# A change to a kernel

A Trainium2 kernel in raw Bass. Each change is traced through the code before it is run; then its result is given, and at the end why.

## The inputs

From the reference program:

~~~python
D_MODEL = 1024
BATCH = 1
SEQ = 256
DEPTH = 2
GRID_W = 64
CTX_LEN = 256
N_MIXERS = 2
EXPAND = 2
D_INNER = EXPAND * D_MODEL
HG_HEAD_DIM = 128
HG_HEADS = D_INNER // HG_HEAD_DIM
HG_CHUNK = 32
N_HG_LAYERS = (DEPTH + 1) // 2
MLA_NOPE_DIM = 128
MLA_ROPE_DIM = 64
MLA_V_DIM = 128
MLA_HEADS = D_INNER // MLA_V_DIM
MLA_Q_RANK = D_MODEL // 4
MLA_KV_RANK = D_MODEL // 8
MLA_SCALE = (MLA_NOPE_DIM + MLA_ROPE_DIM) ** -0.5
N_MLA_LAYERS = DEPTH // 2
ROPE_THETA = 10000.0
ROPE_AXIS_DIM = MLA_ROPE_DIM // 2
Q_BLOCK = 128
NORM_EPS = 1e-6
N_Q_HEADS = 8
N_KV_HEADS = 2
HEAD_DIM = 64
Q_PER_KV = N_Q_HEADS // N_KV_HEADS
ATTN_WIDTH = N_Q_HEADS * HEAD_DIM
KV_WIDTH = N_KV_HEADS * HEAD_DIM
WINDOW = 128
BLOCK = 128
ROPE_BASE = 10000.0
POOL_GROUPS = 4
POOL_GROUP_DIM = 64
POOL_WIDTH = POOL_GROUPS * POOL_GROUP_DIM
POOL_WINDOWS = (2, 4, 8, 16)
FOURIER_GROUPS = 4
FOURIER_GROUP_DIM = 64
FOURIER_WIDTH = FOURIER_GROUPS * FOURIER_GROUP_DIM
N_BRANCHES = 3
D_FF = 2816
def setup_inputs(seed=0):
    out = dict(first_inputs(seed))
    for name, value in second_inputs(seed + 1).items():
        if name != "x":
            out[name + "_2"] = value
    return out
def setup_inputs(seed=0):
    import zlib
    import numpy as np
    out = dict(_drawn_inputs(seed))
    spreads = {}
    factors = {'mla_qa_norm': 2.774,
     'ctx_2': 4.292,
     'norm_mix_2': 8.0,
     'norm_ffn_2': 8.0,
     'attn_sink_2': 8.0,
     'pool_scale_2': 8.0}
    for name, (base, spread) in spreads.items():
        noise = np.random.default_rng([zlib.crc32(name.encode()), seed]).standard_normal(out[name].shape)
        drawn = base * np.exp(spread * noise) if base else spread * noise
        out[name] = __import__('jax').numpy.asarray(drawn.astype(out[name].dtype))
    for name, factor in factors.items():
        out[name] = (out[name] * factor).astype(out[name].dtype)
    return out
~~~

## The kernel

This version passes the check below. Parts that the changes do not touch are left out, as marked.

~~~python
import concourse.bass as bass
from concourse import mybir
from contextlib import ExitStack, contextmanager
import numpy as np
D = 1024
KT = D // 128
CTX = 256
LAT = 256
T = CTX + LAT
NG = T // 128
EPS = 1e-6
HG_HEADS = 16
# ... lines 13 to 56 left out
class Ring:
# ... lines 58 to 62 left out
    def stage(self, name, slots, words, turns, parts):
        need = []
        for j in range(slots):
            lo, hi = j * words, (j + 1) * words
            need.append(max([n + 1 for a, b, s, n in self.last if (a < hi and lo < b) or s == j], default=0))
        self.stages[name] = dict(slots=slots, words=words, turns=turns, parts=parts, first=self.count,
                                 loads=list(self.loads), need=need)
        for j in range(slots):
            self.last.append((j * words, (j + 1) * words, j, self.count + slots * (turns - 1) + j))
            self.loads[j] += 16 * parts[j] * turns
        self.count += slots * turns
        if slots * words > self.WORDS:
            raise ValueError("the slots do not fit")
# ... lines 76 to 78 left out
    def wait_loaded(self, eng, name, j, turn):
        s = self.stages[name]
        eng.wait_ge(self.loaded[j], s["loads"][j] + 16 * s["parts"][j] * (turn + 1))
    def fill(self, sp, name, copies):
        s = self.stages[name]
        def turn_of(t, first):
            for j in range(s["slots"]):
                need = s["need"][j] if first else s["first"] + s["slots"] * (t - 1) + j + 1
                if not first or need:
                    wait_apart(sp, self.used, need)
                for dst, src in copies(j, t):
                    sp.dma_start(dst, src).then_inc(self.loaded[j], 16)
        turn_of(0, True)
        if s["turns"] > 1:
            with sp.Fori(1, s["turns"]) as t:
                turn_of(t, False)
def build(nc, w, const, out):
    F32, I32 = mybir.dt.float32, mybir.dt.int32
    ALU, ACT, AX = mybir.AluOpType, mybir.ActivationFunctionType, mybir.AxisListType.X
    V, S, PE = nc.vector, nc.scalar, nc.tensor
    ctx = ExitStack()
    with ctx:
# ... lines 101 to 104 left out
        ps = ctx.enter_context(nc.psum_tensor("ps", [128, 8, 512], F32))[:, :, :]
        STAT = 7
        def view(ap, *dims, at=0):
            return bass.AP(ap.tensor, ap.offset + at, [list(ap.ap[0])] + [list(d) for d in dims])
# ... lines 109 to 111 left out
        ident = sb("ident", 128)
        ones = {n: sb(f"ones{n}", 128) for n in (1024, 256, 128)}
        VEC = 520
        vecs = sb("vecs", VEC)
        COND, PRE, POST, MIX, FFN, FINAL, OG, QAG, KVG, PSC, ADAB, MODB, CONV = (
            0, 32, 48, 64, 80, 96, 104, 105, 107, 108, 112, 160, 256)
        sil = sb("sil", 32)
        mod_a = [sb(f"mod_a{i}", 48).rearrange("p (m c) -> p m c", c=2) for i in range(2)]
        mod_b = [sb(f"mod_b{i}", 96).rearrange("p (m c) -> p m c", c=2) for i in range(2)]
# ... lines 121 to 134 left out
        at = Place()
        x_in = at(4 * D).rearrange("p (g d) -> p g d", g=4)
        v_in = [at(128) for _ in range(6)]
        at = Place()
# ... lines 139 to 155 left out
        at = Place()
# ... lines 157 to 171 left out
        at = Place()
# ... lines 173 to 198 left out
        at = Place()
# ... lines 200 to 208 left out
        rows_kept, mod_turned, coef_ready = sem("rows_kept"), sem("mod_turned"), sem("coef_ready")
        sig_c, sil_ready = sem("sig_c"), sem("sil_ready")
        mod_summed, mod_ready = sem("mod_summed"), sem("mod_ready")
# ... lines 212 to 220 left out
        y_kept, x_added = sem("y_kept"), sem("x_added")
        mp_full, mp_act_kept, mp_dve_kept, rot_full, z_signed, z_kept = (
            sem("mp_full"), sem("mp_act_kept"), sem("mp_dve_kept"), sem("rot_full"), sem("z_signed"), sem("z_kept"))
        s_full, s_max, s_exp, p_ready, pt_full, pt_kept, pv_full, pv_kept = (
            sem("s_full"), sem("s_max"), sem("s_exp"), sem("p_ready"), sem("pt_full"), sem("pt_kept"), sem("pv_full"),
            sem("pv_kept"))
# ... lines 227 to 233 left out
        ring = Ring(ring_mem, loaded, strips_used)
        ring.stage("ada0", 6, 2048, 2, [1] * 6)
        ring.stage("hg_in", 5, 2048, PAIRS, [1] * 5)
        ring.stage("hg_out", 4, 2048, 2, [1] * 4)
        ring.stage("ada1", 6, 2048, 2, [1] * 6)
        ring.stage("mla_a", 2, 2048, 1, [1, 2])
        ring.stage("mla_z", 4, 2048, 2, [1] * 4)
# ... lines 241 to 248 stand in the diff
            ring.stage(f"down{l}", 4, FT * 128, 2, [1] * 4)
        NORMS = [("hg_pre", 8), ("hg_post", 8), ("mla_pre", 8), ("qa", 2), ("kva", 1), ("mla_post", 8),
                 ("mix0", 8), ("ffn0", 8), ("mix1", 8), ("ffn1", 8), ("final", 8)]
# ... lines 252 to 256 left out
        mod_turn = {"ada0": 0, "ada1": 2, "mod0": 4, "mod1": 8}
        h_end = {name: h_base[name] + 8 * p for name, p in HNORMS}
        def norm_scalar(act, name, src, sq, n, between=lambda: None):
            k_n = dict(NORMS)[name]
            for k in range(k_n):
                S.activation(sq(k), src(k), ACT.Square).then_inc(squared, 1)
# ... lines 263 to 266 left out
            S.activation(root[:, 0:n], ps[:, STAT, 0:n], ACT.Sqrt, bias=eps).then_inc(root_ready, 1)
# ... lines 268 to 278 left out
        def modulate_coef(st, scale, gain):
            V.scalar_tensor_tensor(coef, scale, 1.0, view(gain, (1, 8), (0, 2)), ALU.add, ALU.mult).then_inc(coef_ready, 1)
# ... lines 281 to 283 left out
        def rows_scalar(act, name, first, end):
            def turn(t):
                for g in range(3):
                    wait_strip(act, name, 2 * g + 1, t)
                    S.activation(mod_rows[0:2, g % 2 * 512:g % 2 * 512 + 512], ps[0:2, 3 + g, :], ACT.Copy).then_inc(rows_kept, 1)
            if end - first == 1:
                turn(first)
            else:
                with act.Fori(first, end) as t:
                    turn(t)
# ... lines 294 to 315 left out
        mod_rows = sb("mod_rows", 1024)
        raise_at = sb("raise_at", 10)
        K_c = mod_rows
        masks_i = masks.bitcast(I32).rearrange("p (l t) -> p l t", l=LEVELS)
        block = ctx.enter_context(nc.Block())
        wk = {n: w[n].rearrange("l (k p) n -> l p k n", p=128) for n in
              ("ada_w", "hg_w_in", "hg_w_out", "mla_w_in", "mla_w_qb", "mla_w_kvb", "mla_w_out", "w_mod_2", "w_in_2",
               "w_br_pool_2", "w_br_four_2", "w_out_2", "w_up_2", "w_down_2")}
        def strip(name, j, k):
            return ring.slot(name, j).rearrange("p (k n) -> p k n", k=k)
        HG_ORDER = (2, 3, 0, 4, 1)
        @block.sync
        def _(sp):
            sp.dma_start(x_in[:, 0:2, :], w["ctx"][0].rearrange("(g p) d -> p g d", p=128)).then_inc(x_loaded, 16)
            sp.dma_start(x_in[:, 2:4, :], w["x"][0].rearrange("(g p) d -> p g d", p=128)).then_inc(x_loaded, 16)
            ring.fill(sp, "ada0", lambda j, t: [(strip("ada0", j, 8), wk["ada_w"][0][:, :, bass.ds(t * 1536 + j * 256, 256)])])
            ring.fill(sp, "hg_in", lambda j, t: [(strip("hg_in", j, 8),
                      wk["hg_w_in"][0][:, :, bass.ds(t * 256 + HG_ORDER[j] * 2048, 256)])])
            ring.fill(sp, "hg_out", lambda j, t: [(strip("hg_out", j, 16), wk["hg_w_out"][0][:, :, bass.ds(t * 512 + j * 128, 128)])])
            ring.fill(sp, "ada1", lambda j, t: [(strip("ada1", j, 8), wk["ada_w"][1][:, :, bass.ds(t * 1536 + j * 256, 256)])])
            mw = wk["mla_w_in"][0]
            ring.fill(sp, "mla_a", lambda j, t: [(strip("mla_a", 0, 8), mw[:, :, 0:256])] if j == 0 else
                      [(strip("mla_a", 1, 8)[:, :, 0:192], mw[:, :, 256:448]),
                       (strip("mla_a", 1, 8)[:, :, 192:256], mw[:, :, 384:448])])
            ring.fill(sp, "mla_z", lambda j, t: [(strip("mla_z", j, 8), mw[:, :, bass.ds(t * 1024 + j * 256 + 448, 256)])])
            def mla_b(j, t):
# ... lines 342 to 345 left out
                for k in range(2):
                    src = wk["mla_w_qb"][0][:, k, bass.ds(pair * (2 * QB_W), 2 * QB_W)].rearrange("p (h c) -> p h c", h=2)
                    out_ += [(nope[:, k], src[:, :, 0:128]), (rope[:, k], src[:, :, 128:192])]
                return out_ + [(ring.slot("mla_b", j)[:, 768:1280], wk["mla_w_kvb"][0][:, 0, bass.ds(pair * (2 * KVB_W), 2 * KVB_W)])]
# ... lines 350 to 356 stand in the diff
                        return [(s, wk["w_in_2"][l][:, :, j * 256:j * 256 + 256])]
                    s = s.rearrange("p k (n h c) -> p k n h c", n=2, h=2)
# ... lines 359 to 364 stand in the diff
                    s = strip(f"merge{l}", 3, 8)
                    cols = bass.ds(t * 256, 256)
                    a = w["w_br_attn_2"][l].rearrange("(h j p) n -> h p j n", h=2, p=64)
                    return [(s[0:64, 0:4, :], a[0][:, :, cols]), (s[64:128, 0:4, :], a[1][:, :, cols]),
                            (s[:, 4:6, :], wk["w_br_pool_2"][l][:, :, cols]), (s[:, 6:8, :], wk["w_br_four_2"][l][:, :, cols])]
                ring.fill(sp, f"merge{l}", merge)
                ring.fill(sp, f"out{l}", lambda j, t: [(strip(f"out{l}", j, 8), wk["w_out_2"][l][:, :, j * 256:j * 256 + 256])])
                ring.fill(sp, f"up{l}", lambda j, t: [
                    (strip(f"up{l}", j, 8)[:, :, 0:128], wk["w_up_2"][l][:, :, bass.ds((t * 2 + j) * 128, 128)]),
                    (strip(f"up{l}", j, 8)[:, :, 128:256], wk["w_up_2"][l][:, :, bass.ds((t * 2 + j) * 128 + D_FF, 128)])])
                ring.fill(sp, f"down{l}", lambda j, t: [(strip(f"down{l}", j, FT), wk["w_down_2"][l][:, :, bass.ds(t * 512 + j * 128, 128)])])
            for g in range(4):
                sp.wait_ge(out_kept, g + 1)
            sp.dma_start(out[0].rearrange("(g p) d -> p g d", p=128), o_out).then_inc(out_stored, 16)
            sp.wait_ge(out_stored, 16)
        def wait_h(pe, name, k):
            pe.wait_ge(h_ready, h_base[name] + dict(HNORMS)[name] * (k + 1))
        def strip_used(mm):
            mm.then_inc(strips_used, 1)
        def comb(buf, h, u=None):
            n = (PC if u is None else 128) // (2 * h)
            return view(buf, (2 * h, n), (PC + h, 2), (1, h), at=0 if u is None else u * 128)
        def mods_tensor(pe, name, cond, first, end):
            def turned(g, t):
                pe.wait_ge(rows_kept, t * 3 + (mod_turn[name] * 3 + g + 1))
                for m in range(4):
                    col = t * 24 + (g * 8 + m * 2) if isinstance(t, int) else bass.ds(t * 24 + (g * 8 + m * 2), 2)
                    PE.matmul(ps[:, 6, col:col + 2] if isinstance(t, int) else ps[:, 6, col],
                              mod_rows[0:2, g % 2 * 512 + m * 128:g % 2 * 512 + m * 128 + 128], ident[0:2, 0:2],
                              start=True, stop=True).then_inc(mod_turned, 1)
            def turn(t):
                for j in range(6):
                    ring.wait_loaded(pe, name, j, t)
                    wj = strip(name, j, 8)
                    for k in range(8):
                        mm = PE.matmul(ps[0:2, 3 + j // 2, (j % 2) * 256:(j % 2) * 256 + 256], view(sil, (8, 2), at=cond + k), wj[:, k, :],
                                       start=k == 0, stop=k == 7)
                    strip_used(mm)
                    if j in (3, 5):
                        turned(j // 2 - 1, t)
                turned(2, t)
            if end - first == 1:
                turn(first)
            else:
                with pe.Fori(first, end) as t:
                    turn(t)
        def hg_project_tensor(pe, i, idx):
# ... lines 412 to 426 left out
            wj = strip("hg_in", j, 8)
# ... lines 428 to 526 left out
        def outer_tensor(pe, name, src, n, kts, freed, freed_base):
            def turn(t, reused):
                for j in range(4):
# ... lines 530 to 532 left out
                    wj = strip(name, j, kts)
# ... lines 534 to 539 left out
        def wait_strip(eng, name, j, t):
            s = ring.stages[name]
            eng.wait_ge(strips_used, t * s["slots"] + (s["first"] + j + 1))
        def mla_in_tensor(pe):
            ring.wait_loaded(pe, "mla_a", 0, 0)
            wj = strip("mla_a", 0, 8)
# ... lines 546 to 553 left out
            wj = strip("mla_a", 1, 8)
# ... lines 555 to 558 left out
            with pe.Fori(0, 2) as t:
                for j in range(4):
                    ring.wait_loaded(pe, "mla_z", j, t)
                    pe.wait_ge(z_kept, raised(t * 4 + j))
                    wj = strip("mla_z", j, 8)
# ... lines 564 to 625 left out
        def in_tensor(pe, l):
# ... lines 627 to 631 left out
            wj = strip(name, 0, 8)
            for k in range(8):
                wait_h(pe, f"mix{l}", k)
                mm = PE.matmul(ps[:, 0, :], wj[:, k, 0:128], hT[:, k, :], start=k == 0, stop=k == 7)
            mm.then_inc(in_full, 1)
            for g in range(NG):
                for k in range(8):
                    mm = PE.matmul(ps[:, 1, g * 128:g * 128 + 128], hT[:, k, g * 128:g * 128 + 128], wj[:, k, 128:256],
                                   start=k == 0, stop=k == 7)
            strip_used(mm)
            ring.wait_loaded(pe, name, 1, 0)
            for j in range(4):
                if j == 2:
                    ring.wait_loaded(pe, name, 2, 0)
                wj = strip(name, 1 + j // 2, 8)
                for k in range(8):
                    mm = PE.matmul(ps[:, 2 + j, 0:n], wj[:, k, (j % 2) * 128:(j % 2) * 128 + 128], hT[:, k, c0:T],
                                   start=k == 0, stop=k == 7)
                if j % 2:
                    strip_used(mm)
                else:
                    mm.then_inc(in_full, 1)
            for s, first_bank in ((3, 6), (4, 0)):
# ... lines 655 to 658 left out
                wj = strip(name, s, 8)
                for n_g, g in enumerate(groups):
                    for k in range(8):
                        mm = PE.matmul(ps[:, first_bank + n_g // 2, (n_g % 2) * 256:(n_g % 2) * 256 + 256],
                                       hT[:, k, g * 128:g * 128 + 128], wj[:, k, :], start=k == 0, stop=k == 7)
                    if n_g == 1 and l == 0:
                        mm.then_inc(in_full, 1)
# ... lines 666 to 671 stand in the diff
            nc_, nseq = 2 * len(groups), 2 - l
            combos = [(h2, g) for h2 in range(2) for g in groups]
            pe.wait_ge(in_act_kept, b["act"] + 5)
# ... lines 675 to 680 stand in the diff
                    h2, g = combos[c]
                    nk = CTX if g < 2 else T
                    if c >= 4:
# ... lines 684 to 686 left out
                scores(0)
                scores(1)
                for s in range(nc_ // 2):
# ... lines 690 to 695 stand in the diff
                        pe.wait_ge(p_ready, j * nc_ + (b["combo"] + c + 1))
                        pe.wait_ge(pt_kept, raised(j * nc_ + (b["combo"] + c - 1)))
                        for kg in range(kgs):
# ... lines 699 to 704 stand in the diff
                    g0 = g - g % 2
                    for kg in range(kgs):
# ... lines 707 to 712 stand in the diff
            pe.wait_ge(pv_kept, raised(b["pvk"] + 4))
            for gp in range(2):
                for s in seqs:
# ... lines 716 to 743 left out
        def merge_tensor(pe, l):
# ... lines 745 to 748 left out
            with pe.Fori(0, 4) as t:
                for m in range(2):
                    for j in range(3):
# ... lines 752 to 755 left out
                        wj = strip(name, j, 8)
# ... lines 757 to 762 left out
                    wj = strip(name, 3, 8)
# ... lines 764 to 775 left out
        def out_tensor(pe, l):
            n, c0 = T - CTX * l, CTX * l
            pe.wait_ge(y_ready, raised(8 * l + 8))
            for j in range(4):
                ring.wait_loaded(pe, f"out{l}", j, 0)
                wj = strip(f"out{l}", j, 8)
# ... lines 782 to 788 left out
        def up_tensor(pe, l):
            n, c0 = T - CTX * l, CTX * l
            name = f"up{l}"
            def turn(t, reused):
                for j in range(2):
# ... lines 794 to 796 left out
                    wj = strip(name, j, 8)
# ... lines 798 to 809 left out
        def _(pe):
# ... lines 811 to 819 left out
            for k in range(KT):
                if k >= 4:
                    pe.wait_ge(x_copied, k - 3)
                for g in range(NG):
                    mm = PE.transpose(ps[:, k % 4, g * 128:g * 128 + 128], x_in[:, g, k * 128:k * 128 + 128], ident)
# ... lines 825 to 827 left out
            mods_tensor(pe, "ada0", 0, 0, 1)
            norm_tensor(pe, "hg_pre", lambda k: hT[:, k, :], ones[1024], T)
            mods_tensor(pe, "ada0", 0, 1, 2)
# ... lines 831 to 841 left out
            pe.wait_ge(mod_ready, 1)
            mods_tensor(pe, "ada1", 0, 0, 1)
            norm_tensor(pe, "mla_pre", lambda k: hT[:, k, :], ones[1024], T)
            mods_tensor(pe, "ada1", 0, 1, 2)
# ... lines 846 to 849 left out
            for k in range(KT):
                for g in range(2):
                    mm = PE.transpose(ps[:, 4 + k // 2, (k % 2) * 256 + g * 128:(k % 2) * 256 + g * 128 + 128],
                                      ctx2_in[:, g, k * 128:k * 128 + 128], ident)
                if k % 2:
                    mm.then_inc(x_turned, 1)
            outer_tensor(pe, "mla_out", lambda k: ozm[:, k, :], LAT, 16, y_kept, 8)
            pe.wait_ge(x_copied, KT + 4)
# ... lines 858 to 869 stand in the diff
                merge_tensor(pe, l)
                out_tensor(pe, l)
                norm_tensor(pe, f"ffn{l}", lambda k: hT[:, k, 0:n], ones[1024], n)
                up_tensor(pe, l)
                pe.wait_ge(hid_ready, raised(FT * (l + 1)))
                outer_tensor(pe, f"down{l}", lambda k: hid[:, k, 0:n], n, FT, x_added, XB[f"down{l}"])
            norm_tensor(pe, "final", lambda k: hT[:, k, 0:LAT], ones[1024], LAT)
            pe.wait_ge(h_ready, FINAL_READY)
            for k in range(KT):
                for g in range(2):
                    mm = PE.transpose(ps[:, k // 2, (k % 2) * 256 + g * 128:(k % 2) * 256 + g * 128 + 128],
                                      hT[:, k, g * 128:g * 128 + 128], ident)
                if k % 2:
                    mm.then_inc(o_turned, 1)
        def hg_project_scalar(act, i, idx):
# ... lines 885 to 888 left out
            if idx < 4:
# ... lines 890 to 893 left out
                S.activation(f_st[:, d, m * T:m * T + T], bank, ACT.Sigmoid)
                S.activation(k_st[:, d, m * T:m * T + T], bank, ACT.Sigmoid, scale=-1.0).then_inc(act_freed, 1)
            elif idx < 8:
# ... lines 897 to 900 left out
                S.activation(sg[:, m, :], bank, ACT.Sigmoid).then_inc(sig_ready, 1)
            else:
                S.activation(v_st[:, 2 * m:2 * m + 2, :], bank, ACT.Copy).then_inc(act_freed, 1)
        def hg_keys_scalar(act, i, term):
# ... lines 905 to 909 left out
            S.activation(view(K_c, (2 * h, PC // (2 * h)), (h, 2), (1, h)), comb(Kw, h), ACT.Copy).then_inc(kc_ready, 1)
        def hg_turn_scalar(act, i):
            for n in range(4):
                act.wait_ge(kt_full, i * 4 + n + 1)
                d, half = divmod(n, 2)
                S.activation(kTw[:, d, half * 4:half * 4 + 4, :], ps[:, KTB[n % 2], :], ACT.Copy).then_inc(kt_free, 1)
        def hg_mean_scalar(act, i):
            for hd in range(2):
                act.wait_ge(o_full, raised(i * 2 + hd + 1))
                S.activation(o_sq[:, hd, :], ps[:, OB[hd], :], ACT.Square).then_inc(o_squared, 1)
            for hd in range(2):
                act.wait_ge(ms_full, i * 2 + hd + 1)
                S.activation(hg_root[hd], ps[:, MSB[hd], :], ACT.Sqrt, bias=eps).then_inc(rt_ready, 1)
        hg_root = (root, rstd)
        def y_scalar(act, name, n, base_):
            with act.Fori(0, 2) as t:
                for j in range(4):
                    wait_strip(act, name, j, t)
                    S.activation(view(hT, (1, n), at=t * (4 * T) + j * T), ps[:, j, 0:n], ACT.Copy).then_inc(y_kept, 1)
        def mla_scalar(act):
            with act.Fori(0, 2) as t:
                for j in range(4):
                    wait_strip(act, "mla_z", j, t)
                    act.wait_ge(z_kept, raised(t * 4 + j))
                    S.activation(sgm[:, j % 2, :], ps[:, 3 + j % 2, :], ACT.Sigmoid).then_inc(z_signed, 1)
# ... lines 935 to 937 left out
            with act.Fori(0, PAIRS // 2) as t:
                for j in range(2):
                    p = t * 2 + j
                    act.wait_ge(mp_full, p * 5 + 1)
                    S.activation(qn.rearrange("p h t -> p (h t)"), ps[:, 4, :], ACT.Copy).then_inc(mp_act_kept, 1)
                    for hd in range(2):
                        act.wait_ge(mp_full, p * 5 + 3 + hd)
                        S.activation(kn[:, hd, :], ps[:, hd, :], ACT.Copy).then_inc(mp_act_kept, 1)
                    for c in range(4):
                        act.wait_ge(s_max, p * 4 + c + 1)
                        S.activation(Pm[:, c, :], ps[:, c, :], ACT.Exp, scale=MLA_SCALE, bias=stm[:, c, 1:2],
                                     accum_out=stm[:, c, 2:3]).then_inc(s_exp, 1)
                    for c in range(4):
                        hd, qg = divmod(c, 2)
                        act.wait_ge(pt_full, p * 4 + c + 1)
                        S.activation(PTm[:, hd, :, qg * 128:qg * 128 + 128],
                                     ps[:, 4 + c % 2, :].rearrange("p (g q) -> p g q", g=NG), ACT.Copy).then_inc(pt_kept, 1)
        def in_scalar(act, l):
# ... lines 956 to 958 left out
            S.activation(kb, ps[:, 0, :], ACT.Copy).then_inc(in_act_kept, 1)
            for j in range(4):
# ... lines 961 to 964 left out
                S.activation(q_raw[:, j, 0:T - c0], ps[:, 2 + j, 0:T - c0], ACT.Copy).then_inc(in_act_kept, 1)
        def attend_scalar(act, l):
# ... lines 967 to 970 left out
            with act.Fori(0, 4) as j:
                def exp(c):
# ... lines 973 to 975 left out
                    S.activation(sc[:, c % 4, 0:nk], sc[:, c % 4, 0:nk], ACT.Exp, bias=stb[:, c % 4, 1:2],
                                 accum_out=stb[:, c % 4, 2:3])
                    S.activation(stb[:, c % 4, 3:4], sink[:, bass.ds(j + (l * 8 + h2 * 4), 1)], ACT.Exp,
                                 bias=stb[:, c % 4, 1:2]).then_inc(s_exp, 1)
                def keep(c):
                    h2, g = combos[c]
                    kgs = 2 if g < 2 else 4
                    act.wait_ge(pt_full, j * nc_ + (b["combo"] + c + 1))
                    if c % 2 == 0:
# ... lines 985 to 998 stand in the diff
            b = base(l)
            ns = 2 - l
            for gp in range(2):
                act.wait_ge(br_full, b["br"] + 2 + 2 * ns + gp + 1)
                S.activation(brT[:, 4 + gp, l * 256:T], ps[:, gp, l * 256:T], ACT.Identity,
                             scale=vecs[:, PSC + 2 * l + gp:PSC + 2 * l + gp + 1]).then_inc(br_act_kept, 1)
            for ct in range(2):
                act.wait_ge(br_full, b["br"] + 4 + 2 * ns + ns * (ct + 1))
                S.activation(brT[:, 6 + ct, l * 256:T], ps[:, 6 + ct, l * 256:T], ACT.Copy).then_inc(br_act_kept, 1)
        def merge_scalar(act, l):
            n = T - CTX * l
            with act.Fori(0, 4) as t:
                for m in range(2):
                    act.wait_ge(mg_read, raised(t * 2 + (m + 8 * l)))
                    for j in range(3):
                        wait_merge(act, l, t, m, j)
                        S.activation(gts[:, j, 0:n], ps[:, j, 0:n], ACT.Sigmoid).then_inc(gates_ready, 1)
        def up_scalar(act, l):
            n = T - CTX * l
            def tap(k, f, part):
                return vecs[:, bass.ds(f + (CONV + (l * 3 + k) * 44 + part * FT), 1)]
            with act.Fori(0, FT // 2) as t:
                for j in range(2):
# ... lines 1022 to 1025 left out
                    for part in range(2):
                        S.activation(acc[:, 2 * j + part, 0:n], ps[:, 2 * j + part, 0:n], ACT.Identity,
                                     scale=tap(1, f, part)).then_inc(tap_ready, 1)
                for j in range(2):
                    f = t * 2 + j
                    act.wait_ge(conv_ready, f + (FT * l + 1))
                    S.activation(sgf[:, j, 0:n], acc[:, 2 * j + 1, 0:n], ACT.Sigmoid).then_inc(sf_ready, 1)
        @block.scalar
        def _(act):
# ... lines 1035 to 1037 left out
            act.dma_start(sink, bass.AP(w["attn_sink_2"].tensor, 0, [[0, 128], [1, 16]])).then_inc(vec_loaded, 16)
            act.wait_ge(vec_ready, 1)
            S.activation(sil, vecs[:, 0:32], ACT.Sigmoid).then_inc(sig_c, 1)
            xcol = lambda k: xT[:, k, :]
            act.wait_ge(x_copied, KT)
            norm_scalar(act, "hg_pre", xcol, lambda k: hT[:, k, :], T, lambda: rows_scalar(act, "ada0", 0, 1))
            rows_scalar(act, "ada0", 1, 2)
# ... lines 1045 to 1063 left out
            rows_scalar(act, "ada1", 0, 1)
            act.wait_ge(x_added, 8)
            norm_scalar(act, "mla_pre", xcol, lambda k: hT[:, k, :], T)
            rows_scalar(act, "ada1", 1, 2)
            modulate_scalar(act, "mla_pre", mod_a[1], (0, 1))
            mla_scalar(act)
            y_scalar(act, "mla_out", LAT, 8)
            act.wait_ge(y_kept, 16)
# ... lines 1072 to 1082 stand in the diff
                branches_scalar(act, l)
                merge_scalar(act, l)
                act.wait_ge(x_added, 24 + 16 * l)
                norm_scalar(act, f"ffn{l}", lambda k: xT[:, k, c0:T], lambda k: hT[:, k, 0:n], n)
                modulate_scalar(act, f"ffn{l}", mod_b[l][:, 24:32, :], range(l, 2))
                up_scalar(act, l)
            act.wait_ge(x_added, 48)
            norm_scalar(act, "final", lambda k: xT[:, k, CTX:T], lambda k: hT[:, k, 0:LAT], LAT)
            for k in range(8):
                act.wait_ge(normed, sq_base["final"] + k + 1)
                S.activation(hT[:, k, 0:LAT], hT[:, k, 0:LAT], ACT.Identity, scale=vecs[:, FINAL + k:FINAL + k + 1]).then_inc(h_ready, 1)
        def hg_unpack_vector(dve, st, i):
# ... lines 1095 to 1099 left out
            V.tensor_tensor(view(Qw, (PC, 2), (1, PC)), view(q_st, (0, 2), (1, PC)), f_st, ALU.mult)
# ... lines 1101 to 1104 left out
            V.tensor_tensor(k_sum, k_st[:, 0, :], k_st[:, 1, :], ALU.add).then_inc(unpacked, 1)
        def hg_scores_vector(dve, st, i, term):
# ... lines 1107 to 1118 left out
            V.tensor_tensor(comb(Kw, h), comb(Kw, h), view(Tw, (2 * h, n), (-PC - h, 2), (0, h), at=PC + h), ALU.mult)
            dve.wait_ge(lv_full, i * 16 + 2 * term + 2)
            V.tensor_tensor(comb(Qw, h), comb(Qw, h), view(Tw, (2 * h, n), (PC - h, 2), (0, h), at=h), ALU.mult).then_inc(merged, 1)
            for b in range(2):
                mask = view(masks_i, (0, 4), (1, 128), at=(term - 1) * 128)
# ... lines 1124 to 1143 left out
        def hg_gate_vector(dve, i, idx):
# ... lines 1145 to 1152 left out
            else:
                V.tensor_tensor(view(oz, (1, T), at=(i * 2 + m) * T), bank, sg[:, m, :], ALU.mult).then_inc(dve_freed, 1)
        def hg_read_vector(dve, st, i):
            for hd in range(2):
# ... lines 1157 to 1160 left out
                V.scalar_tensor_tensor(zs, o_tmp[:, hd, :], vecs[:, OG:OG + 1], hg_root[hd], ALU.mult, ALU.mult).then_inc(o_ready, 1)
        def post_vector(dve, st, name, gate, gain, c0, n):
# ... lines 1163 to 1166 left out
            for k in range(8):
# ... lines 1168 to 1173 left out
                ins.then_inc(x_added, 1)
        def mod_vector(dve, name, turns, dst, bias):
            dve.wait_ge(mod_turned, (mod_turn[name] + turns) * 12)
            m = turns * 12
            V.tensor_tensor(dst, ps[:, 6, 0:2 * m].rearrange("p (m c) -> p m c", c=2), view(vecs, (1, m), (0, 2), at=bias),
                            ALU.add).then_inc(mod_ready, 1)
# ... lines 1180 to 1183 left out
        def mla_vector(dve, st):
# ... lines 1185 to 1199 left out
            V.scalar_tensor_tensor(kva, kva, vecs[:, KVG:KVG + 1], rstd, ALU.mult, ALU.mult).then_inc(normed, 1)
# ... lines 1201 to 1239 left out
        def attend_vector(dve, st, l):
# ... lines 1241 to 1245 left out
            with st.loop(0, 4, 1 + 4 * nc_) as j:
                dve.wait_ge(rot_full, j + (b["rot"] + 2))
                raw = view(q_raw, (1, LAT), at=j * T + lat0)
                V.tensor_tensor(q_rot, ps[:, 0, 0:LAT], sinb, ALU.mult)
                if l == 0:
                    V.tensor_copy(qj[:, 0:CTX], view(q_raw, (1, CTX), at=j * T))
                st.link(V.tensor_tensor(qj[:, CTX:T], raw, cosb, ALU.mult))
                V.tensor_tensor(qj[:, CTX:T], qj[:, CTX:T], q_rot, ALU.add).then_inc(qj_ready, 1)
                def top(c):
# ... lines 1255 to 1262 left out
                    else:
                        st.link(V.scalar_tensor_tensor(x, ps[:, 2 + c % 4, 0:nk], ATT_SCALE, amask[:, g - 2, :], ALU.mult, ALU.add))
                    st.link(V.reduce_max(stb[:, c % 4, 0:1], x, AX))
                    V.tensor_scalar(stb[:, c % 4, 1:2], stb[:, c % 4, 0:1], sink[:, bass.ds(j + (l * 8 + h2 * 4), 1)], -1.0,
                                    ALU.max, ALU.mult).then_inc(s_max, 1)
                def norm(c):
# ... lines 1269 to 1271 left out
                    st.link(V.tensor_tensor(stb[:, c % 4, 4:5], stb[:, c % 4, 2:3], stb[:, c % 4, 3:4], ALU.add))
# ... lines 1273 to 1276 left out
                for s in range(nc_ // 2):
                    if 2 * s + 2 < nc_:
                        top(2 * s + 2)
# ... lines 1280 to 1285 stand in the diff
            for gp in range(2):
                dve.wait_ge(br_full, b["br"] + gp + 1)
                V.tensor_copy(pooled[:, gp, l * 256:T], ps[:, gp, l * 256:T]).then_inc(br_dve_kept, 1)
            for n in range(2 * ns):
# ... lines 1290 to 1293 left out
        def merge_vector(dve, st, l):
            n, c0 = T - CTX * l, CTX * l
            with st.loop(0, 4, 2) as t:
                for m in range(2):
# ... lines 1298 to 1305 left out
                    st.link(V.tensor_tensor(brg[:, 0, 0:n], brg[:, 0, 0:n], brg[:, 1, 0:n], ALU.add))
                    V.tensor_tensor(view(yT, (1, n), at=M * T + c0), brg[:, 0, 0:n], brg[:, 2, 0:n], ALU.add).then_inc(y_ready, 1)
        def add_gated(k, bank, gate, l):
            for c in range(l, 2):
                cols = view(xT, (1, 256), at=k * T + c * 256)
                ins = V.scalar_tensor_tensor(cols, ps[:, bank, (c - l) * 256:(c - l) * 256 + 256],
                                             gate(k, c), cols, ALU.mult, ALU.add)
            ins.then_inc(x_added, 1)
        def out_vector(dve, l):
            for j in range(4):
                for m in range(2):
# ... lines 1317 to 1321 left out
                    add_gated(k, k, lambda k, c: mod_b[l][:, 16 + k, c:c + 1], l)
        def up_vector(dve, st, l):
            n, ns = T - CTX * l, 2 - l
            def tap(k, f, part):
                return vecs[:, bass.ds(f + (CONV + (l * 3 + k) * 44 + part * FT), 1)]
            with st.loop(0, FT // 2, 4) as t:
# ... lines 1328 to 1340 left out
                for j in range(2):
# ... lines 1342 to 1344 left out
                    V.tensor_tensor(view(hid, (1, n), at=f * T), acc[:, 2 * j, 0:n], sgf[:, j, 0:n], ALU.mult).then_inc(hid_ready, 1)
# ... lines 1346 to 1351 left out
        def _(dve):
# ... lines 1353 to 1363 left out
            V.tensor_copy(vecs[:, 432:520], ps[:, 7, 0:88]).then_inc(vec_ready, 1)
            dve.wait_ge(sig_c, 1)
            V.tensor_tensor(sil, sil, vecs[:, 0:32], ALU.mult).then_inc(sil_ready, 1)
# ... lines 1367 to 1372 left out
            mod_vector(dve, "ada0", 2, mod_a[0], ADAB)
            dve.wait_ge(mod_ready, 1)
            modulate_coef(st, mod_a[0][:, 8:16, :], vecs[:, PRE:PRE + 8])
# ... lines 1376 to 1392 left out
            post_vector(dve, st, "hg_post", mod_a[0][:, 16:24, :], vecs[:, POST:POST + 8], 0, T)
            norm_vector(dve, st, "mla_pre", T)
            normed_vector("mla_pre", xcol, 0, T)
            mod_vector(dve, "ada1", 2, mod_a[1], ADAB + 24)
            dve.wait_ge(mod_ready, 2)
            dve.wait_ge(x_added, 8)
            modulate_coef(st, mod_a[1][:, 8:16, :], vecs[:, PRE + 8:PRE + 16])
            mla_vector(dve, st)
            for n in range(4):
                dve.wait_ge(x_turned, KT + n + 1)
                V.tensor_copy(xT[:, 2 * n:2 * n + 2, 0:CTX], ps[:, 4 + n, :].rearrange("p (k t) -> p k t", k=2)).then_inc(x_copied, 1)
            dve.wait_ge(h_ready, h_end["mla_pre"])
# ... lines 1405 to 1416 stand in the diff
                merge_vector(dve, st, l)
                out_vector(dve, l)
                dve.wait_ge(h_ready, h_end[f"mix{l}"])
                modulate_coef(st, mod_b[l][:, 32:40, :], vecs[:, FFN + 8 * l:FFN + 8 * l + 8])
# ... lines 1421 to 1438 left out
        def _(pool):
            pool.dma_start(ident, const["ident"]).then_inc(tab_loaded, 16)
# ... lines 1441 to 1525 left out
~~~

## The check

Each version is built for the chip and then run in the instruction-level simulator with its race detector on. The run must end, and the outputs must be finite and agree with the reference within bounds. A version can fail by a data race, a semaphore race, a deadlock, NaN or inf, wrong values, a read of memory that it has not written, or a refusal by the build. The simulator fills memory that was never written with NaN and refuses most reads of bytes that still belong to an earlier tile.

## Change 1, to the kernel above

~~~diff
--- before.py
+++ after.py
@@ -241,8 +241,11 @@
         ring.stage("mla_b", 2, 1280, PAIRS // 2, [5, 5])
         ring.stage("mla_out", 4, 2048, 2, [1] * 4)
         for l in range(2):
-            ring.stage(f"mod{l}", 6, 2048, 4, [1] * 6)
+            if l == 0:
+                ring.stage("mod0", 6, 2048, 4, [1] * 6)
             ring.stage(f"in{l}", 5, 2048, 1, [1, 4, 4, 1, 1])
+            if l == 0:
+                ring.stage("mod1", 6, 2048, 4, [1] * 6)
             ring.stage(f"merge{l}", 4, 2048, 4, [1, 1, 1, 4])
             ring.stage(f"out{l}", 4, 2048, 1, [1] * 4)
             ring.stage(f"up{l}", 2, 2048, FT // 2, [2] * 2)
@@ -350,7 +353,8 @@
             ring.fill(sp, "mla_b", mla_b)
             ring.fill(sp, "mla_out", lambda j, t: [(strip("mla_out", j, 16), wk["mla_w_out"][0][:, :, bass.ds(t * 512 + j * 128, 128)])])
             for l in range(2):
-                ring.fill(sp, f"mod{l}", lambda j, t: [(strip(f"mod{l}", j, 8), wk["w_mod_2"][l][:, :, bass.ds(t * 1536 + j * 256, 256)])])
+                if l == 0:
+                    ring.fill(sp, "mod0", lambda j, t: [(strip("mod0", j, 8), wk["w_mod_2"][0][:, :, bass.ds(t * 1536 + j * 256, 256)])])
                 def w_in(j, t):
                     s = strip(f"in{l}", j, 8)
                     if j not in (1, 2):
@@ -359,6 +363,8 @@
                     return [(s[:, :, n, h, :], wk["w_in_2"][l][:, :, 256 + h * 256 + j * 128 - 128 + n * 64:][:, :, 0:64])
                             for n in range(2) for h in range(2)]
                 ring.fill(sp, f"in{l}", w_in)
+                if l == 0:
+                    ring.fill(sp, "mod1", lambda j, t: [(strip("mod1", j, 8), wk["w_mod_2"][1][:, :, bass.ds(t * 1536 + j * 256, 256)])])
                 def merge(j, t):
                     if j < 3:
                         return [(strip(f"merge{l}", j, 8), wk["w_in_2"][l][:, :, bass.ds(t * 256 + (1280 + j * 1024), 256)])]
@@ -666,6 +672,20 @@
                 strip_used(mm)
             pe.wait_ge(in_act_kept, b["act"] + 2)
             PE.matmul(ps[:, 2, 0:LAT], rotb, kb[:, CTX:T], start=True, stop=True).then_inc(rot_full, 1)
+        def side_turned(pe, j, n):
+            pe.wait_ge(rows_kept, j * 6 + (mod_turn["mod1"] * 3 + n + 1))
+            for m in range(2):
+                PE.matmul(ps[:, 0, n * 4 + m * 2:n * 4 + m * 2 + 2], mod_rows[0:2, n % 2 * 512 + m * 128:n % 2 * 512 + m * 128 + 128],
+                          ident[0:2, 0:2], start=True, stop=True).then_inc(mod_turned, 1)
+        def side_tensor(pe, j, n):
+            if n:
+                side_turned(pe, j, n - 1)
+            ring.wait_loaded(pe, "mod1", n, j)
+            wj = strip("mod1", n, 8)
+            for k in range(8):
+                mm = PE.matmul(ps[0:2, 0, 256:512], view(sil, (8, 2), at=16 + k), wj[:, k, :], start=k == 0, stop=k == 7)
+            strip_used(mm)
+        SIDE_OF = ((0, 1), (2, None), (3, 4), (5, None))
         def attend_tensor(pe, l):
             b = base(l)
             groups = range(2 * l, NG)
@@ -675,6 +695,8 @@
             pe.wait_ge(in_dve_kept, b["dve"] + 5 - 2 * l)
             pe.wait_ge(qj_ready, b["qj"] + 1)
             with pe.Fori(0, 4) as j:
+                if l == 0:
+                    pe.wait_ge(mod_ready, j + 3)
                 PE.matmul(ps[:, 0, 0:LAT], rotb, q_raw[:, j, LAT * (1 - l):LAT * (1 - l) + LAT], start=True, stop=True).then_inc(rot_full, 1)
                 pe.wait_ge(qj_ready, j + (b["qj"] + 2))
                 def scores(c):
@@ -690,6 +712,8 @@
                     if 2 * s + 2 < nc_:
                         scores(2 * s + 2)
                         scores(2 * s + 3)
+                    if l == 0:
+                        side_tensor(pe, j, SIDE_OF[s][0])
                     for c in (2 * s, 2 * s + 1):
                         h2, g = combos[c]
                         kgs = 2 if g < 2 else 4
@@ -699,6 +723,8 @@
                             mm = PE.transpose(ps[:, (6, 1)[c % 2], kg * 128:kg * 128 + 128],
                                               sc[:, c % 4, kg * 128:kg * 128 + 128], ident)
                         mm.then_inc(pt_full, 1)
+                    if l == 0 and SIDE_OF[s][1] is not None:
+                        side_tensor(pe, j, SIDE_OF[s][1])
                     if s == 0:
                         pe.wait_ge(pv_kept, raised(j + b["pvk"]))
                     pe.wait_ge(pt_kept, raised(j * nc_ + (b["combo"] + 2 * s + 2)))
@@ -707,6 +733,10 @@
                         mm = PE.matmul(ps[h2 * 64:h2 * 64 + 64, 7, g0 * 128:g0 * 128 + 256], vb[:, kg, h2 * 64:h2 * 64 + 64],
                                        PTb[:, kg, :], start=kg == 0, stop=kg == kgs - 1)
                     mm.then_inc(pv_full, 1)
+                if l == 0:
+                    side_turned(pe, j, 5)
+            if l == 0:
+                pe.wait_ge(mod_ready, 7)
         def branches_tensor(pe, l):
             b = base(l)
             seqs = range(l, 2)
@@ -858,12 +888,12 @@
             norm_tensor(pe, "mla_post", lambda k: ozm[:, k, :], ones[1024], LAT)
             for l in range(2):
                 n, c0 = T - CTX * l, CTX * l
-                pe.wait_ge(mod_ready, 2 + l)
-                if l == 1:
-                    pe.wait_ge(x_added, 32)
-                mods_tensor(pe, f"mod{l}", 16, 0, 1)
+                if l == 0:
+                    pe.wait_ge(mod_ready, 2)
+                    mods_tensor(pe, "mod0", 16, 0, 1)
                 norm_tensor(pe, f"mix{l}", lambda k: hT[:, k, :], ones[1024], T)
-                mods_tensor(pe, f"mod{l}", 16, 1, 4)
+                if l == 0:
+                    mods_tensor(pe, "mod0", 16, 1, 4)
                 in_tensor(pe, l)
                 attend_tensor(pe, l)
                 branches_tensor(pe, l)
@@ -985,14 +1015,21 @@
                         act.wait_ge(pv_full, j * (nc_ // 2) + (b["pv"] + c // 2))
                     S.activation(PTb[:, 0:kgs, (g % 2) * 128:(g % 2) * 128 + 128],
                                  ps[:, (6, 1)[c % 2], 0:kgs * 128].rearrange("p (g q) -> p g q", g=kgs), ACT.Copy).then_inc(pt_kept, 1)
+                def side(n):
+                    wait_strip(act, "mod1", n, j)
+                    S.activation(mod_rows[0:2, n % 2 * 512:n % 2 * 512 + 256], ps[0:2, 0, 256:512], ACT.Copy).then_inc(rows_kept, 1)
                 exp(0)
                 exp(1)
                 for s in range(nc_ // 2):
                     if 2 * s + 2 < nc_:
                         exp(2 * s + 2)
                         exp(2 * s + 3)
+                    if l == 0:
+                        side(SIDE_OF[s][0])
                     keep(2 * s)
                     keep(2 * s + 1)
+                    if l == 0 and SIDE_OF[s][1] is not None:
+                        side(SIDE_OF[s][1])
                 act.wait_ge(pv_full, j * (nc_ // 2) + (b["pv"] + nc_ // 2))
                 S.activation(view(brT, (1, T - CTX * l), at=j * T + CTX * l), ps[:, 7, CTX * l:T], ACT.Copy).then_inc(pv_kept, 1)
         def branches_scalar(act, l):
@@ -1072,11 +1109,13 @@
             norm_scalar(act, "mla_post", lambda k: hT[:, k, 0:LAT], lambda k: ozm[:, k, :], LAT)
             for l in range(2):
                 n, c0 = T - CTX * l, CTX * l
-                rows_scalar(act, f"mod{l}", 0, 1)
+                if l == 0:
+                    rows_scalar(act, "mod0", 0, 1)
                 act.wait_ge(x_added, 16 + 16 * l)
                 act.wait_ge(x_copied, KT + 4)
                 norm_scalar(act, f"mix{l}", xcol, lambda k: hT[:, k, :], T)
-                rows_scalar(act, f"mod{l}", 1, 4)
+                if l == 0:
+                    rows_scalar(act, "mod0", 1, 4)
                 modulate_scalar(act, f"mix{l}", mod_b[l][:, 0:8, :], (0, 1))
                 in_scalar(act, l)
                 attend_scalar(act, l)
@@ -1280,6 +1319,10 @@
                         top(2 * s + 3)
                     norm(2 * s)
                     norm(2 * s + 1)
+                if l == 0:
+                    dve.wait_ge(mod_turned, j * 12 + (mod_turn["mod1"] * 12 + 12))
+                    V.tensor_tensor(view(mod_b[1], (2, 12), (1, 2), at=j * 24), ps[:, 0, 0:24].rearrange("p (m c) -> p m c", c=2),
+                                    view(vecs, (1, 12), (0, 2), at=j * 12 + MODB + 48), ALU.add).then_inc(mod_ready, 1)
         def branches_vector(dve, l):
             b = base(l)
             ns = 2 - l
@@ -1405,12 +1448,18 @@
             post_vector(dve, st, "mla_post", mod_a[1][:, 16:24, :], vecs[:, POST + 8:POST + 16], CTX, LAT)
             for l in range(2):
                 n, c0 = T - CTX * l, CTX * l
+                def mix_coef():
+                    dve.wait_ge(x_added, 16 + 16 * l)
+                    modulate_coef(st, mod_b[l][:, 8:16, :], vecs[:, MIX + 8 * l:MIX + 8 * l + 8])
+                if l == 1:
+                    dve.wait_ge(mod_ready, 7)
+                    mix_coef()
                 norm_vector(dve, st, f"mix{l}", T)
                 normed_vector(f"mix{l}", xcol, 0, T)
-                mod_vector(dve, f"mod{l}", 4, mod_b[l], MODB + 48 * l)
-                dve.wait_ge(mod_ready, 3 + l)
-                dve.wait_ge(x_added, 16 + 16 * l)
-                modulate_coef(st, mod_b[l][:, 8:16, :], vecs[:, MIX + 8 * l:MIX + 8 * l + 8])
+                if l == 0:
+                    mod_vector(dve, "mod0", 4, mod_b[0], MODB)
+                    dve.wait_ge(mod_ready, 3)
+                    mix_coef()
                 in_vector(dve, st, l)
                 attend_vector(dve, st, l)
                 branches_vector(dve, l)
~~~

### Trace

1. The diff in order:
   - Ring stages: `mod1` (6 slots, 4 turns) moves between `in0` and `merge0`.
   - Sync queue: the `mod1` fill moves to the same place.
   - PE helpers: `side_turned`, `side_tensor` and `SIDE_OF`, using bank 0, `mod_rows`, `rows_kept`, `mod_turned` and `strips_used`.
   - `attend_tensor`, l = 0: waits on `mod_ready`, side calls at each s, and `side_turned(5)` at the trip end.
   - PE main: `mods_tensor` for mod1 goes, with the waits `mod_ready` 3 and `x_added` 32.
   - ACT: `side(n)` inside the loop; `rows_scalar` for mod1 goes.
   - DVE: an add from bank 0 into `mod_b[1]` each trip.
   - DVE main: for l = 1, `mix_coef` comes before the norm.

2. Ring. Stage order and fill order are both mod0, in0, mod1, merge0. PE consumes in that order too: `in_tensor(0)`, side work in `attend_tensor(0)`, then `merge_tensor(0)`. `need`, `first` and `loads` are computed from stage order. Slot 5 is absent from in0; its `need` comes from mod0's last turn through `s == j`. In later turns the fill waits for `first + 6*(t-1) + j + 1`, slot j's previous use. Four trips of strips 0..5 give 24 uses, equal to slots times turns. Counts agree.

3. `strips_used` on ACT: `wait_strip(act, "mod1", n, j)` waits for `6j + first + n + 1`. Trip 0, n=0: first+1; trip 2, n=3: first+16; trip 3, n=5: first+24. PE raises it once per strip in order n=0..5. Are all six called? With l=0, `nc_` is 8, s runs 0..3, and `SIDE_OF` gives 0,1 / 2 / 3,4 / 5. Yes.

4. `rows_kept`: earlier stages give 3 per turn over 8 turns, so 24. `side_turned` waits for `6j + 24 + n + 1`: 25 first, 40 for trip 2 n=3, 48 last. ACT adds six per trip. `mod_turned`: 12 per turn over 8 turns is 96; the side adds 2 per n, 12 per trip. DVE waits for 108, 132 at j=2, 144 at j=3. Both match.

5. `mod_ready`: ada0 makes 1, ada1 makes 2, mod0 makes 3, the trips make 4..7. PE at the top of trip j waits for j+3: 3, 4, 5, 6. After the loop it waits for 7. Each wait names the previous trip's add, and only DVE increments it. No different increment can meet a wait.

6. Bank 0, trip start. The rot matmul writes columns 0:256 and DVE reads them into `q_rot`. Could the first side matmul, or `side_turned` at columns 0:24, collide with that read? PE waits `qj_ready` at `j + b + 2`, raised by the DVE add that consumes `q_rot`, before any score or side work. The read is finished.

7. Bank 0 against ACT. ACT reads `ps[0:2, 0, 256:512]` after strip n's last matmul. The next PE write to bank 0 is `side_turned(n)`, which first waits for that copy's `rows_kept`; the next strip comes after it. Between them PE writes score banks 2..5, transpose banks 6 and 1, and PV bank 7. The Trainium skill's PSUM page treats any two engines in one bank and quadrant as a collision, disjoint columns included, but here the wait separates them.

8. Bank 0 against DVE's final add. DVE waits for all 12 turned matmuls, the last behind ACT's sixth copy. PE's next bank-0 write, the rot matmul or a branch matmul, waits for the add's `mod_ready`. This holds for trip 0, trip 2 and the exit at 7.

9. Accumulation bits. Each strip is eight consecutive matmuls with start on k=0, and no other bank-0 matmul lies between them. Turned matmuls use start alone. The PSUM page says start clears bits, not data, so the earlier columns survive. DVE reads columns 0:24 and six n with two m of two columns write exactly 24.

10. `mod_rows` reuse: ACT writes half `n%2` for n after strip n is used. PE put `side_turned(n-1)` before strip n, so turned(n-2), the last reader of that half, is earlier still. PE matmuls complete in program order by the TensorE page. At the trip crossing, side(0) of j+1 follows turned(5) of j. For mod0's last turned, the first mod1 strip is later. Only 256 columns are written and only m=0,1 are read: nothing stale is read.

11. Values. Strip n covers columns `1536j + 256n`, the 128-blocks `12j + 2n + m`. Destination `j*24` with step 2 is block 12j; bias is `MODB + 48 + 12j`, ending at 256 = CONV. `sil` at 16+k is the old cond. The add has one PSUM input, one SBUF input and an SBUF output, which is legal.

12. Deadlock question, trip by trip. PE s=0: scores 2,3; strip 0; transposes 0,1; turned(0) and strip 1; PV. ACT s=0: exp 2,3; side 0; keep 0,1; side 1. turned(0) needs side 0, which follows exps whose scores are already issued. PE s=1 turned(1) needs side 1, which precedes exp 4. s=2: turned(2) needs side 2, in ACT's s=1 before the keeps; turned(3) needs side 3, after exp 6,7, whose scores PE issued first. s=3: turned(4) needs side 4, after keep 4,5, whose transposes are issued. The end needs side 5, before keep 6. The printed `keep` waits only for an earlier pair's PV. DVE's wait comes after its norms, which feed the transposes. The slot waits in `scores` and `top` are left out, but the diff does not reorder those calls. No cycle shows.

13. Removed PE waits for l = 1. Can `norm_tensor("mix1")` run ahead of down0? ACT still waits `x_added` 32 before squaring, and `norm_tensor` consumes those squares. `in_tensor` follows `wait_h`, and h follows DVE work after x_added 32. Bank 6's old mod1 sums no longer exist.

14. `coef` is now written before the mix1 norm. Could ACT still read it for ffn0? `x_added` 32 needs down0, hence `hid`, hence the up matmuls reading ffn0's h, made by those ACT reads. The chain closes it. The `coef_ready` order is unchanged: mix0, ffn0, mix1. The coefficient read of `mod_b[1]` waits for `mod_ready` 7; ACT's shift read stands behind `modulate_scalar`'s wait, whose lines are left out, though coef_ready's order carries it.

15. `st.loop(0, 4, 1 + 4*nc_)` counts links; the new add calls no `st.link`, so the count stands. No new buffer is allocated.

16. Weighing: no fault found. The riskiest access is bank 0 shared among three engines, closed by `pe.wait_ge(rows_kept, ...)` within a trip and `pe.wait_ge(mod_ready, j + 3)` between trips. The forecast is a pass, with remaining risk in the left-out waits.

Verdict before the run: it passes the check (chance of passing: 86 in 100).

### Result

The version passed the check.

## Why change 1 passed

A near version failed with a data race:

~~~text
PsumBankConflict: PSUM bank conflict (core 0): PE WRITE(ps) and the earlier DVE READ(ps) both use PSUM bank 0, partitions 0-31, and nothing orders them: the earlier instruction is DVE instruction #1033 and engine PE is only synchronized with DVE instructions through #1032.
Prior Instruction I-6599 : DVE TensorTensor out=[dt.float32@mod_b1_set:R[DVE_tmp_6610][[96, 128], [1, 24]]] in=[dt.float32@ps_set:[[4096, 128], [1, 24]], dt.float32@vecs_set:R[DVE_tmp_6604][[520, 128], [1, 12], [0, 2]]] op=AluOpType.add  update:S[mod_ready]++1
[cut]
~~~

From that version to this one:

~~~diff
--- before.py
+++ after.py
@@ -736,4 +736,6 @@
                 if l == 0:
                     side_turned(pe, j, 5)
+            if l == 0:
+                pe.wait_ge(mod_ready, 7)
         def branches_tensor(pe, l):
             b = base(l)
~~~

The weak place is PSUM bank 0 when `attend_tensor` for l = 0 ends. In each trip DVE's last act is the add that reads `ps[:, 0, 0:24]` into `mod_b[1]`. Inside the loop, `pe.wait_ge(mod_ready, j + 3)` holds PE's next bank-0 write. At j = 1, 2, 3 it asks for 4, 5, 6, the adds of trips 0, 1, 2; at j = 0 it asks for mod0's value, 3. No wait in the loop covers trip 3's add, which raises 7. Only `pe.wait_ge(mod_ready, 7)` after the loop does. The next wait, on `pv_kept`, is raised by ACT and says nothing of DVE's add.

The near version differs in that wait alone. Its message names the DVE add into `mod_b1` (I-6599, `update:S[mod_ready]++1`) and says PE is synchronized only through #1032, while the add is #1033. The PE write is cut off. It is likely the first branch matmul into bank 0, since DVE later copies `ps[:, gp, l * 256:T]` with gp = 0.

The deciding rule is in the message and in the Trainium skill's PSUM page: two engines on one bank and quadrant must be ordered. The page describes the collision as an error with wrong data on the chip; no chip run of the near version is shown.

The trace in hindsight. The forecast was right, and step 8 decided it: it takes bank 0 to "the exit at 7", exactly the wait that the near version lacks.
Step 5 is false in "Each wait names the previous trip's add": at j = 0 the wait for 3 names mod0's add; 4, 5 and 6 name those of trips 0 to 2.
Step 12 is false in "waits only for an earlier pair's PV": `keep` also waits for `pt_full` at `j * nc_ + (b["combo"] + c + 1)`. The transposes concerned are issued earlier, so its conclusion stands.
Step 9 is loose in "Turned matmuls use start alone": the code gives each one `start=True, stop=True`, a group of one matmul, so its conclusion stands.
Step 16 names `j + 3` for between trips and omits the exit wait.
Steps 12 to 15 lean on left-out lines (`scores`, `norm_tensor`, `modulate_scalar`, `st.loop`). The pass settles those doubts for the simulator.

To carry over. When a loop-top wait protects a PSUM bank from the previous trip's read by another engine, check that a separate wait after the loop covers the last trip's read before the next code writes that bank.
